# A change to a kernel

A Trainium2 kernel in raw Bass. Each change is traced through the code before it is run; then its result is given, and at the end why.

## The inputs

From the reference program:

~~~python
D_MODEL = 1024
BATCH = 1
SEQ = 2048
DEPTH = 1
CHUNK = 64
Q_BLOCK = 128
A_HEADS = 4
A_DH = D_MODEL // 16
B_HEADS = 8
B_DH = D_MODEL // 16
IDX_HEADS = 16
IDX_DH = 64
TOPK_MAX = 256
D_FF = 4 * D_MODEL
EPS = 1e-6
D_MIX = A_HEADS * 2 * A_DH + B_HEADS * B_DH
IN_SIZES = (A_HEADS * 2 * A_DH, A_HEADS * 2 * A_DH, A_HEADS * 2 * A_DH,
            B_HEADS * B_DH, B_DH, B_DH,
            IDX_HEADS * IDX_DH, IDX_DH, IDX_HEADS)
N_IN = sum(IN_SIZES)
kernel_name = "hybrid_diffattn_dsa_adaln_block"
_drawn_inputs = setup_inputs
def setup_inputs(seed: int = 0) -> dict:
    key = jax.random.key(seed)
    ks = jax.random.split(key, 16)
    nrm = jax.random.normal
    f32 = jnp.float32
    return {
        "x": nrm(ks[0], (BATCH, SEQ, D_MODEL), f32),
        "c": nrm(ks[1], (BATCH, D_MODEL), f32),
        "norm1_g": 1.0 + 0.02 * nrm(ks[2], (DEPTH, D_MODEL), f32),
        "norm2_g": 1.0 + 0.02 * nrm(ks[3], (DEPTH, D_MODEL), f32),
        "w_ada": nrm(ks[4], (DEPTH, D_MODEL, 6 * D_MODEL), f32) * D_MODEL ** -0.5,
        "b_ada": 0.02 * nrm(ks[5], (DEPTH, 6 * D_MODEL), f32),
        "w_in": nrm(ks[6], (DEPTH, D_MODEL, N_IN), f32) * D_MODEL ** -0.5,
        "lam_q1": 0.1 * nrm(ks[7], (DEPTH, A_DH), f32),
        "lam_k1": 0.1 * nrm(ks[8], (DEPTH, A_DH), f32),
        "lam_q2": 0.1 * nrm(ks[9], (DEPTH, A_DH), f32),
        "lam_k2": 0.1 * nrm(ks[10], (DEPTH, A_DH), f32),
        "subln_g": 1.0 + 0.02 * nrm(ks[11], (DEPTH, 2 * A_DH), f32),
        "w_out": nrm(ks[12], (DEPTH, D_MIX, D_MODEL), f32) * D_MIX ** -0.5,
        "w_ff1": nrm(ks[13], (DEPTH, D_MODEL, D_FF), f32) * D_MODEL ** -0.5,
        "w_ff2": nrm(ks[14], (DEPTH, D_FF, D_MODEL), f32) * D_FF ** -0.5,
        "final_g": 1.0 + 0.02 * nrm(ks[15], (D_MODEL,), f32),
    }
def setup_inputs(seed=0):
    import zlib
    import numpy as np
    out = dict(_drawn_inputs(seed))
    spreads = {}
    factors = {'norm2_g': 10.555,
     'lam_q1': 37.576,
     'lam_k1': 59.432,
     'lam_q2': 33.307,
     'lam_k2': 53.107,
     'subln_g': 7.725,
     'final_g': 7.947}
    for name, (base, spread) in spreads.items():
        noise = np.random.default_rng([zlib.crc32(name.encode()), seed]).standard_normal(out[name].shape)
        drawn = base * np.exp(spread * noise) if base else spread * noise
        out[name] = __import__('jax').numpy.asarray(drawn.astype(out[name].dtype))
    for name, factor in factors.items():
        out[name] = (out[name] * factor).astype(out[name].dtype)
    return out
~~~

## The kernel

This version passes the check below. Parts that the changes do not touch are left out, as marked.

~~~python
import math
from contextlib import ExitStack
import concourse.bass as bass
from concourse import mybir
F32 = mybir.dt.float32
F32R = mybir.dt.float32r
I32 = mybir.dt.int32
U8 = mybir.dt.uint8
I8 = mybir.dt.int8
ALU = mybir.AluOpType
ACT = mybir.ActivationFunctionType
AX = mybir.AxisListType
P = 128
SEQ = 2048
DM = 1024
KT = DM // P
FF = 4 * DM
NB = SEQ // P
GT = 512
NG = SEQ // GT
DH = 64
A_HEADS, B_HEADS, I_HEADS = 4, 8, 16
N_IN = 3280
CT = (N_IN + P - 1) // P
LAST_COLS = N_IN - (CT - 1) * P
R_AQ, R_AK, R_AV, R_BQ, R_BK, R_BV, R_IQ, R_IK, R_IW = 0, 512, 1024, 1536, 2048, 2112, 2176, 3200, 3264
# ... lines 27 to 33 left out
TOPK_ROUNDS = 24
SHIFT_EXP = -12.0 * math.log(2.0)
SCH = 1024
QU = 3
# ... lines 38 to 41 left out
INDEX_TILES = list(range(R_IQ // P, CT))
SPLIT = 12
def bc(ap, n=P):
    return ap.partition_broadcast(n)
class Scratch:
    def __init__(self, nc):
        def t(name, shape):
            return nc.dram_tensor("dram_" + name, shape, F32, kind="Internal").ap()
        self.proj_hi = t("proj_hi", [CT * P, SEQ])
# ... lines 51 to 57 stand in the diff
        self.h2 = t("h2", [SEQ, DM])
        self.aop = t("aop", [7, FF // 2, SEQ // 2])
# ... lines 60 to 62 left out
        def sb(name, shape, dt=F32):
            return ctx.enter_context(nc.sbuf_tensor(name, shape, dt))
        self.ident = sb("ident", [P, P])
        self.cols = sb("cols", [P, 4, KT])
        self.neg_lam = sb("neg_lam", [P, 1])
def index_projection(nc, keep, scr, x, w_in, ht_hi, ht_lo, xt_first, ada_first, lamt, w_early, c, norm1_g, norm2_g, w_ada, b_ada,
# ... lines 69 to 78 left out
    TG = GT // P
    EV = 2
    WS = 3
    PB = 3
# ... lines 83 to 88 left out
    with ExitStack() as ctx:
        def sb(name, shape, dt=F32):
            return ctx.enter_context(nc.sbuf_tensor(name, shape, dt))
        def sem(name):
            return ctx.enter_context(nc.semaphore(name))
# ... lines 94 to 111 left out
        w_hi = sb("w_hi", [P, WS, KT, P], F32R)
        w_lo = sb("w_lo", [P, WS, KT, P], F32R)
        ev_hi = sb("ev_hi", [P, EV, GT], F32R)
        ev_lo = sb("ev_lo", [P, EV, GT], F32R)
        scale = sb("scale", [P, 1])
        tps = ctx.enter_context(nc.psum_tensor("tps", [P, 4, GT], F32))
        ps = ctx.enter_context(nc.psum_tensor("ps", [P, PB, GT], F32))
# ... lines 119 to 133 left out
        s_wlo = sem("s_w_lo")
        s_mm = sem("s_products")
        s_ehi = sem("s_evac_hi")
        s_elo = sem("s_evac_lo")
        s_st = [sem(f"s_stored{n}") for n in range(EV)]
# ... lines 139 to 144 left out
        s_id = sem("s_ident")
# ... lines 146 to 150 left out
        s_vt = sem("s_vectors_turned")
# ... lines 152 to 172 left out
        with nc.Block(no_gpsimd_drain=True) as block:
# ... lines 174 to 211 left out
            def _(sp):
                sp.dma_start(ccol[:], c.rearrange("o (p k) -> p (o k)", k=KT)).then_inc(s_c, 16)
                for at, e in enumerate(FIRST_CHUNKS):
                    if at == 2:
                        sp.dma_start(xt(0)[:], x_view[0]).then_inc(s_x[0], 16)
                    for h in range(2):
                        sp.dma_start(ada_in(at, h), ada_view[:, h * KH:(h + 1) * KH, e * GT:(e + 1) * GT]
                                     ).then_inc(s_ada[at][h], 16)
                for i in (1, 2):
                    tile = INDEX_TILES[i]
                    sp.dma_start(raw(i), w_view[:, :, tile * P:(tile + 1) * P]).then_inc(s_we[i - 1], 16)
                sp.dma_start(xt(1)[:], x_view[1]).then_inc(s_x[1], 16)
                for n, (i, g) in enumerate(order):
                    if n % EARLY == 0 and n // EARLY + 2 < NG:
                        sp.wait_ge(s_tp, KT * (n // EARLY + 1))
                        sp.dma_start(xt(n // EARLY)[:], x_view[n // EARLY + 2]).then_inc(s_x[n // EARLY % 2], 16)
                    sp.wait_ge(s_elo, n + 1)
                    row = INDEX_TILES[i] * P
                    for part, dst in ((ev_hi, scr.proj_hi), (ev_lo, scr.proj_lo)):
                        sp.dma_start(dst[row:row + P, g * GT:(g + 1) * GT],
                                     part[:, n % EV, :].bitcast(F32)).then_inc(s_st[n % EV], 16)
                sp.wait_ge(s_gr, 1)
                sp.dma_start(scr.gates.rearrange("n (k p) -> (n k) p", p=P), grow[:]).then_inc(s_gate, 16)
                for slot in range(EV):
                    sp.wait_ge(s_st[slot], 32 * (len(order) // EV))
                sp.wait_ge(s_gate, 16)
# ... lines 238 to 454 left out
            def _(pe):
# ... lines 456 to 493 left out
                for n, (i, g) in enumerate(order):
# ... lines 495 to 500 left out
                    if i < EARLY:
                        if g == 0:
                            pe.wait_ge(s_wlo, i + 1)
                        unit(n, i, g)
                        part = i - 1 if g == 0 else i
                        if g + 1 < NG and part in (0, 1):
                            turn(g + 1, part)
# ... lines 508 to 515 stand in the diff
        self.kind, self.engine, self.cost, self.key = kind, engine, cost, key
        self.after, self.end, self.of = list(after), None, None
        self.block, self.k, self.head, self.c = (fields.get(x) for x in ("block", "k", "head", "c"))
# ... lines 519 to 524 stand in the diff
        streams[stream].append(job)
        return job
    freed, n = [], 0
    for k, b in enumerate(range(2, NB)):
# ... lines 529 to 548 left out
        for r in range(TOPK_ROUNDS):
# ... lines 550 to 553 left out
            last = put(chain, Step("judge", "DVE", 0.4, where, [last], block=b, k=k, r=r, on_act=on_act,
                                   last=(r + 1) % 8 == 7))
# ... lines 556 to 574 stand in the diff
                mm.of = put("evac_lo", Step("evac_lo", "DVE", 0.75, 50 + where, [evac], tile=tile, g=g, n=m))
                mm.of.n_lo = n_lo
# ... lines 577 to 580 left out
    plan, at = [], {name: 0 for name in streams}
# ... lines 582 to 585 left out
        after = list(job.after)
# ... lines 587 to 612 left out
        _, name, job, begin = best
        at[name] += 1
        job.end = clock[job.engine] = begin + job.cost
# ... lines 616 to 620 left out
    for job in plan:
        if job.kind in ("start", "judge"):
            marks[job.k % 2] += 1
        if job.kind in ("start", "judge", "count", "mask"):
            job.marks = marks[job.k % 2]
    return plan, streams
def indexing(nc, keep, scr, w_in, ht_hi, ht_lo):
    w_view = w_in[0].rearrange("(k p) e -> p k e", p=P)
    plan, streams = indexing_plan()
    units = []
    for job in streams["index"]:
        if job.unit == len(units):
# ... lines 633 to 639 stand in the diff
        def sem(name):
            return ctx.enter_context(nc.semaphore(name))
# ... lines 642 to 645 left out
        ident_r = sb("ident_r", [I_HEADS, I_HEADS], F32R)
# ... lines 647 to 651 left out
        w_hi = sb("r_w_hi", [P, 2, KT, P], F32R)
        w_lo = sb("r_w_lo", [P, 2, KT, P], F32R)
        ev_hi = sb("r_ev_hi", [P, 2, GT], F32R)
        ev_lo = sb("r_ev_lo", [P, 2, GT], F32R)
        scale = sb("r_scale", [P, len(REST_TILES)])
        steps = sb("steps", [P, 2, TOPK_ROUNDS])
        tk = sb("tk", [P, 2, 8])
        sps = ctx.enter_context(nc.psum_tensor("isps", [P, 2, SCH], F32))
        ps = ctx.enter_context(nc.psum_tensor("r_ps", [P, 4, GT], F32))
        s_k = sem("s_ki_in")
        s_iwt = sem("s_iw_in")
        s_id = sem("s_ident_r")
# ... lines 664 to 672 left out
        s_mst = [sem(f"s_mask_stored{n}") for n in range(2)]
        s_kept = [sem(f"s_rank_kept{n}") for n in range(3)]
# ... lines 675 to 677 left out
        s_wlo = sem("s_rest_w_lo")
        s_mm = sem("s_rest_products")
        s_ehi = sem("s_rest_evac_hi")
        s_elo = sem("s_rest_evac_lo")
        s_st = [sem(f"s_rest_stored{n}") for n in range(2)]
        s_sc = sem("s_rest_scales")
        TK_NT, TK_N, TK_G, TK_R, TK_LO, TK_HI, TK_NEED, TK_T = range(8)
        with nc.Block(no_gpsimd_drain=True) as block:
            @block.sync
            def _(sp):
                def load_unit(n):
                    b, head, _ = units[n]
                    if n >= IQU:
                        sp.wait_ge(s_qk, units[n - IQU][2])
                    row = R_IQ + head * DH
                    for dst, src in ((q_hi, scr.proj_hi), (q_lo, scr.proj_lo)):
                        view = src[row:row + 2 * DH, b * P:(b + 1) * P].rearrange("(m p) q -> p m q", p=DH)
                        for r in range(2):
                            sp.dma_start(dst[r * DH:(r + 1) * DH, n % IQU].bitcast(F32), view).then_inc(s_q[n % IQU], 16)
                load_unit(0)
                for r, src in enumerate((scr.proj_hi, scr.proj_lo)):
                    sp.dma_start(ki[r * DH:(r + 1) * DH].bitcast(F32), src[R_IK:R_IK + DH, :]).then_inc(s_k, 16)
                for dst, src in ((w_hi, scr.proj_hi), (w_lo, scr.proj_lo)):
                    sp.dma_start(dst[0:I_HEADS].rearrange("h s k c -> h (s k c)").bitcast(F32),
                                 src[R_IW:R_IW + I_HEADS, :]).then_inc(s_iwt, 16)
                for n in range(1, len(units)):
                    load_unit(n)
            @block.gpsimd
            def _(pool):
                def load_w(i):
                    tile = REST_TILES[i]
                    if i:
                        pool.wait_ge(s_wlo, i)
                    pool.dma_start(w_raw[:], w_view[:, :, tile * P:(tile + 1) * P]).then_inc(s_w, 16)
                load_w(0)
# ... lines 713 to 723 stand in the diff
                        for part, dst in ((ev_hi, scr.proj_hi), (ev_lo, scr.proj_lo)):
                            pool.dma_start(dst[job.tile * P:(job.tile + 1) * P, job.g * GT:(job.g + 1) * GT],
                                           part[:, job.n % 2, :].bitcast(F32)).then_inc(s_st[job.n % 2], 16)
# ... lines 727 to 732 left out
                    elif job.kind == "keep":
                        pool.wait_ge(s_acc, job.n)
                        length = P * (job.block + 1)
                        pool.dma_start(scr.ranks[job.block - SPLIT, :, 0:length],
                                       ranks[job.k % 3][:, 0:length]).then_inc(s_kept[job.k % 3], 16)
# ... lines 738 to 748 stand in the diff
                pe.wait_ge(s_iwt, 32)
                for n in range(2, NB):
# ... lines 751 to 756 left out
                for job in plan:
                    if job.kind == "score":
# ... lines 759 to 765 left out
                        for a in range(0, job.width, GT):
                            b = min(a + GT, job.width)
                            for part, q in enumerate((q_hi, q_lo)):
                                mm = nc.tensor.matmul(sps[:, job.n % 2, a:b], q[:, job.unit % IQU, job.head % 2, :],
                                                      ki[:, job.c * SCH + a:job.c * SCH + b],
                                                      start=part == 0, stop=part == 1)
# ... lines 772 to 792 stand in the diff
            def _(act):
                nc.scalar.activation(ident_r[:], keep.ident[0:I_HEADS, 0:I_HEADS], ACT.Copy).then_inc(s_id, 1)
                for job in plan:
                    if job.kind == "relu":
                        act.wait_ge(s_qk, job.n + 1)
                        if job.n >= 2:
                            act.wait_ge(s_acc, job.n - 1)
                        nc.scalar.activation(spare[:, job.n % 2, 0:job.width], sps[:, job.n % 2, 0:job.width],
                                             ACT.Relu).then_inc(s_relu, 1)
                    elif job.kind == "count" and job.on_act:
                        length, q = P * (job.block + 1), job.k % 2
                        act.wait_ge(s_thr[q], job.marks)
                        if job.r == 0 and job.k >= 2:
                            act.wait_ge(s_mst[q], 16 * (job.k // 2))
                        nc.scalar.activation(below[:, q, 0:length].bitcast(I8), ranks[job.k % 3][:, 0:length], ACT.Sign,
                                             bias=tk[:, q, TK_NT:TK_NT + 1],
                                             accum_out=tk[:, q, TK_N:TK_N + 1]).then_inc(s_cnt[q], 1)
                    elif job.kind == "split":
                        act.wait_ge(s_w, 16 * (job.n + 1))
# ... lines 812 to 830 stand in the diff
                step = [0]
# ... lines 832 to 848 left out
                for job in plan:
# ... lines 850 to 919 left out
                    elif job.kind == "lo":
                        dve.wait_ge(s_whi, job.n + 1)
                        nc.vector.tensor_tensor(w_lo[:, job.n % 2], w_raw[:], w_hi[:, job.n % 2].bitcast(F32),
                                                ALU.subtract).then_inc(s_wlo, 1)
# ... lines 924 to 989 stand in the diff
RING = 4
def output_mlp(nc, keep, scr, late, block, done, x, subln_g, w_out, w_ff1, w_ff2, final_g, out):
# ... lines 992 to 994 left out
    HF = FF // 2
# ... lines 996 to 999 left out
    PAIRS = HF // (2 * P)
# ... lines 1001 to 1004 left out
    with ExitStack() as ctx:
        def sb(name, shape, dt=F32):
            return ctx.enter_context(nc.sbuf_tensor(name, shape, dt))
        def sem(name):
            return late.enter_context(nc.semaphore(name))
        with ExitStack() as one:
            def sb1(name, shape, dt=F32):
                return one.enter_context(nc.sbuf_tensor(name, shape, dt))
# ... lines 1013 to 1066 left out
        s_in = [sem(f"s_mix_in{n}") for n in range(2)]
# ... lines 1068 to 1128 left out
        def steps(eng, step, weights=None, early=None):
# ... lines 1130 to 1768 left out
            def add(ii, t):
                dve.wait_ge(c_bk, NT * ii + t + 1)
                def from_bank(dst, src, done=False):
                    ins = nc.vector.tensor_tensor(total[:, dst, t, :], ps[:, t], total[:, src, t, :], ALU.add)
                    if done:
                        ins.then_inc(c_ev, 1)
                if ii == 1:
                    dve.wait_ge(c_x, t + 1)
                    from_bank(B_Z, B_X, True)
                elif ii == 2:
                    from_bank(B_Y, B_X)
                    dve.wait_ge(c_ev, t + 1)
                    from_bank(B_Z, B_Z, True)
                elif ii == 3:
                    from_bank(B_X, B_X, True)
                elif ii == 4:
                    dve.wait_ge(c_ev, NT + t + 1)
                    from_bank(B_W, B_Z)
                    from_bank(B_Y, B_Y, True)
                elif ii == 5:
                    dve.wait_ge(c_pa, t + 1)
                    from_bank(B_Z, B_Z, True)
                elif ii == 6:
                    dve.wait_ge(c_pa, NT + t + 1)
                    from_bank(B_Y, B_Y, True)
# ... lines 1794 to 1949 left out
    def __init__(self, kind, engine, cost, key, group=None, after=(), score=None, **fields):
        self.kind, self.engine, self.cost, self.key, self.group = kind, engine, cost, key, group
        self.after, self.score, self.end = list(after), score, None
        self.n = self.relu = self.turn = self.read = self.marks = self.n_unit = None
        self.what, self.block, self.head = fields.get("what"), fields.get("block"), fields.get("head")
# ... lines 1955 to 1957 left out
        self.r, self.first, self.tiles = fields.get("r"), fields.get("first"), fields.get("tiles")
        self.of, self.pv, self.on_act = fields.get("of"), fields.get("pv"), fields.get("on_act")
        self.slot, self.reader = fields.get("slot"), None
class Group:
    def __init__(self, block, g, n):
        self.block, self.g, self.n, self.sparse, self.heads, self.tiles = block, g, n, g >= 2, [], block + 1
# ... lines 1964 to 1971 left out
    units, groups, masks, reads = 0, [], {}, {}
    last_read = last_combine = None
    def add(stream, job):
        streams[stream].append(job)
        return job
# ... lines 1977 to 1980 left out
    kept, last = {}, None
    for i in range(SPLIT, NB):
        length, size, where = P * (i + 1), P * (i + 1) / SCH, 6 * i - 18.0
# ... lines 1984 to 1994 left out
        kept[i] = add("keep", Job("keep", "Q", 4.0, where, None, [last], block=i, length=length))
# ... lines 1996 to 2070 left out
    for job in streams["turned"]:
        job.reader = reader[job.slot - PT] if job.slot >= PT else None
    return streams
def attention_plan():
    streams = attention_streams()
    plan, by_number, turns = [], [], []
    clock = dict(PE=0.0, ACT=0.0, DVE=0.0, Q=0.0)
    unit_of, unit_left, unit_end = {}, [], []
    at = {name: 0 for name in streams}
    total = {}
    for job in streams["score"]:
# ... lines 2082 to 2084 left out
        after = list(job.after)
# ... lines 2086 to 2095 left out
        elif job.kind in ("turn", "back") and len(turns) >= TR:
            after.append(turns[-TR].of)
        elif job.kind in ("turned", "backed"):
# ... lines 2099 to 2123 left out
        _, name, job, begin = best
        at[name] += 1
        job.end = clock[job.engine] = begin + job.cost
# ... lines 2127 to 2135 left out
        elif job.kind in ("turn", "back"):
            job.turn = len(turns)
            turns.append(job)
        elif job.kind in ("turned", "backed"):
# ... lines 2140 to 2143 left out
    for job in plan:
        if job.kind in ("start", "judge"):
            marks += 1
        if job.kind in ("start", "judge", "count", "mask"):
# ... lines 2148 to 2162 left out
        if job.kind in ("combine", "sums"):
# ... lines 2164 to 2166 left out
    for job in plan:
        if job.kind == "turn":
# ... lines 2169 to 2175 stand in the diff
    for job in plan:
        if job.kind == "score" and job.n_unit > seen:
            seen = job.n_unit
            row = {"sparse": R_BQ, "map1": R_AQ}[job.what]
            head = job.head * (2 if job.what == "map1" else 1)
# ... lines 2181 to 2186 stand in the diff
        def sem(name):
            return late.enter_context(nc.semaphore(name))
# ... lines 2189 to 2195 left out
        ka = sb("ka", [P, 2 * A_HEADS, SEQ], F32R)
# ... lines 2197 to 2204 left out
        steps = sb("steps2", [P, TOPK_ROUNDS])
        tk = sb("tk2", [P, 8])
        stat = sb("stat", [P, 8, 4])
        rinv = sb("rinv", [P, 8])
        fac = sb("fac", [P, 2])
# ... lines 2210 to 2216 stand in the diff
        s_negm = sem("s_maxima")
        s_exp = sem("s_exps")
# ... lines 2219 to 2224 left out
        s_mst = sem("s_mix_stored")
# ... lines 2226 to 2230 left out
        s_id = sem("s_stacked")
        s_rank = sem("s_rank_in")
        s_thr = sem("s_threshold")
        s_cnt = sem("s_counted")
# ... lines 2235 to 2240 stand in the diff
                row, b, _ = units[n]
                if n >= QU:
                    sp.wait_ge(s_qk, units[n - QU][2])
                for dst, src in ((q_hi, scr.proj_hi), (q_lo, scr.proj_lo)):
                    view = src[row:row + 4 * DH, b * P:(b + 1) * P].rearrange("(m p) q -> p m q", p=DH)
                    for r in range(2):
# ... lines 2247 to 2281 stand in the diff
                if job.kind == "fetch":
                    if job.block > SPLIT:
                        pool.wait_ge(s_mask, job.block - SPLIT)
# ... lines 2285 to 2293 left out
                elif job.kind == "backed" or job.kind == "out" and not g.sparse:
# ... lines 2295 to 2298 left out
                        pool.wait_ge(s_oe, g.n + 1)
                        col, width = g.g * 2 * P, 2 * P
# ... lines 2301 to 2306 stand in the diff
                    length = P * (asked + 1)
                    pool.dma_start(chosen[:, 0:length],
                                   scr.masks[asked, :, 0:length]).then_inc(s_cl, 16)
                    asked += 1
            assert asked == NB
# ... lines 2312 to 2321 stand in the diff
                    if unit > seen:
                        seen = unit
                        pe.wait_ge(s_q[unit % QU], 64 * (unit // QU + 1))
# ... lines 2325 to 2335 stand in the diff
                                                  keys[:, job.c * SCH + a:job.c * SCH + b],
                                                  start=n == 0, stop=n == 1)
                    mm.then_inc(s_qk, 1)
# ... lines 2339 to 2354 left out
                elif job.kind == "pv":
                    g = job.group
                    pe.wait_ge(s_te, job.of.turn + 1)
                    if job.first == 0 and g.n:
                        pe.wait_ge(s_oe, g.n)
# ... lines 2360 to 2365 stand in the diff
                                                  pt[:, slot, at * 2 * P:(at + 1) * 2 * P],
# ... lines 2367 to 2376 left out
                elif job.kind == "back":
# ... lines 2378 to 2385 left out
                                              start=True, stop=True)
# ... lines 2387 to 2392 stand in the diff
            for job in plan:
# ... lines 2394 to 2399 left out
                elif job.kind == "count" and job.on_act:
                    act.wait_ge(s_thr, job.marks)
                    nc.scalar.activation(tie[:, 0:job.length].bitcast(I8), rank[:, 0:job.length], ACT.Sign,
                                         bias=tk[:, TK_NT:TK_NT + 1],
                                         accum_out=tk[:, TK_N:TK_N + 1]).then_inc(s_cnt, 1)
                elif job.kind == "turned":
                    act.wait_ge(s_t, job.of.turn + 1)
                    if job.reader:
                        act.wait_ge(s_pv, job.reader.pv + 1)
                    width = job.tiles * 2 * P
                    nc.scalar.activation(pt[:, job.slot % PT, 0:width], tps[:, job.of.turn % TR, 0:width],
                                         ACT.Copy).then_inc(s_te, 1)
# ... lines 2412 to 2437 left out
        def _(dve):
# ... lines 2439 to 2453 left out
            for job in plan:
# ... lines 2455 to 2511 left out
                elif job.kind == "bias":
# ... lines 2513 to 2515 left out
                    else:
                        dve.wait_ge(s_cl, 16 * (b - SPLIT + 1))
                    nc.vector.scalar_tensor_tensor(out=bias[:, b % 2, 0:n], in0=chosen[:, 0:n], scalar=-BIG,
# ... lines 2519 to 2524 stand in the diff
                        if job.what == "map2":
# ... lines 2526 to 2565 left out
        stores = [job.group.block for job in plan
                  if job.kind == "backed" or job.kind == "out" and not job.group.sparse]
# ... lines 2568 to 2577 left out
        self.s_mst, self.first_mix, self.mix = s_mst, first_mix, mix
def hybrid_block(nc, x, c, norm1_g, norm2_g, w_ada, b_ada, w_in, lam_q1, lam_k1, lam_q2, lam_k2,
                 subln_g, w_out, w_ff1, w_ff2, final_g, out):
    scr = Scratch(nc)
    with ExitStack() as ctx:
        keep = Keep(nc, ctx)
        first = nc.free_semaphores[0]
        with ExitStack() as over:
            over.enter_context(nc.sbuf_tensor("first_high_group", [P, KT, GT], F32))
            w_early = over.enter_context(nc.sbuf_tensor("w_early", [P, 2, KT, P], F32))
            over.enter_context(nc.sbuf_tensor("before_last_group", [P, 2 * KT * GT - 2 * KT * P - 4 * DH], F32))
            lamt = over.enter_context(nc.sbuf_tensor("lamt", [P, 4, DH], F32))
            xt_first = over.enter_context(nc.sbuf_tensor("xt_first", [P, GT // P, DM], F32))
            over.enter_context(nc.sbuf_tensor("first_low_group", [P, KT, GT], F32))
            ada_first = over.enter_context(nc.sbuf_tensor("ada_first", [P, 3, KT, GT], F32))
        with ExitStack() as inner:
            ht_hi = inner.enter_context(nc.sbuf_tensor("ht_hi", [P, NG, KT, GT], F32R))
# ... lines 2595 to 2608 stand in the diff
def kernel(**inputs):
# ... lines 2610 to 2622 left out
~~~

## The check

Each version is built for the chip and then run in the instruction-level simulator with its race detector on. The run must end, and the outputs must be finite and agree with the reference within bounds. A version can fail by a data race, a semaphore race, a deadlock, NaN or inf, wrong values, a read of memory that it has not written, or a refusal by the build. The simulator fills memory that was never written with NaN and refuses most reads of bytes that still belong to an earlier tile.

## Change 1, to the kernel above

~~~diff
--- before.py
+++ after.py
@@ -51,7 +51,7 @@
         self.proj_lo = t("proj_lo", [CT * P, SEQ])
         self.gates = t("gates", [2, DM])
         self.mix = t("mix", [SEQ, DM])
-        self.av = t("av", [A_HEADS * 2 * DH, SEQ])
+        self.av = t("av", [SEQ, A_HEADS * 2 * DH])
         self.masks = nc.dram_tensor("dram_masks", [NB, P, SEQ], U8, kind="Internal").ap()
         self.ranks = t("ranks", [NB - SPLIT, P, SEQ])
         self.x1 = t("x1", [SEQ, DM])
@@ -508,8 +508,10 @@
                     else:
                         pe.wait_ge(s_wlo, i + 1)
                         unit(n, i, g)
-REST_TILES = list(range(INDEX_TILES[0]))
-FULL_TILES = range(R_AV // P, R_AV // P + 4)
+VALUE_TILES = list(range(R_AV // P, R_AV // P + 4))
+OTHER_TILES = [tile for tile in range(R_IQ // P) if tile not in VALUE_TILES]
+REST_TILES = OTHER_TILES[0:4] + VALUE_TILES + OTHER_TILES[4:]
+PAIRS = [n for n in range(len(REST_TILES)) if REST_TILES[n] in VALUE_TILES[0::2]]
 IQU = 2
 class Step:
     def __init__(self, kind, engine, cost, key, after=(), **fields):
@@ -519,6 +521,8 @@
         self.width, self.unit, self.r, self.on_act = (fields.get(x) for x in ("width", "unit", "r", "on_act"))
         self.n, self.tile, self.g, self.part = (fields.get(x) for x in ("n", "tile", "g", "part"))
         self.chunks, self.last, self.marks, self.n_lo = fields.get("chunks"), fields.get("last"), None, None
+def read_through(i):
+    return 4 * (i + (2 if i in PAIRS else 1))
 def indexing_streams():
     streams = dict(index=[], relu=[], add=[], chain0=[], chain1=[], keep=[], split=[], lo=[], mm=[], evac=[], evac_lo=[])
     def put(stream, job):
@@ -556,19 +560,24 @@
         freed.append(put(chain, Step("mask", "DVE", 1.2 + 6.6 * size, k + 1.5, [last], block=b, k=k)))
     units = []
     n_lo = 0
+    los = {}
     for i, tile in enumerate(REST_TILES):
-        before = [units[4 * (i - 1) - 1]] if i >= 2 else []
+        before = ([units[read_through(i - 2) - 1]] if i >= 2 else []) + ([los[i - 1]] if i - 1 in los else [])
         split = put("split", Step("split", "ACT", 1.05, 100 + i - 1.5, before, tile=tile, n=i))
-        lo = put("lo", Step("lo", "DVE", 1.25, 100 + i - 1.5, [split], tile=tile, n=i))
-        for g in range(NG):
-            m = 4 * i + g
-            full = tile in FULL_TILES
-            where = 100 + i + g / NG
+        los[i] = put("lo", Step("lo", "DVE", 1.25, 100 + i - 1.5, [split], tile=tile, n=i))
+        if i in PAIRS:
+            continue
+        first, weights = (i - 1, [los[i - 1], los[i]]) if i - 1 in PAIRS else (i, [los[i]] if i in los else [])
+        steps = 4 * (i + 1 - first)
+        for g in range(steps):
+            m = 4 * first + g
+            full = tile in VALUE_TILES
+            where = 100 + first + 4 * g / steps / NG * (i + 1 - first)
             for k in range(KT):
-                mm = put("mm", Step("mm", "PE", 0.68, where + k / 40, [lo] + ([units[m - 4].of] if m >= 4 else []),
-                                    tile=tile, g=g, part=k, n=m))
+                mm = put("mm", Step("mm", "PE", 0.68, where + k / 40, weights + ([units[m - 4].of] if m >= 4 else []),
+                                    tile=REST_TILES[first], g=g, part=k, n=m))
             evac = put("evac", Step("evac", "ACT", 0.6, 50 + where, [mm] + ([units[m - 2].of] if m >= 2 else []),
-                                    tile=tile, g=g, n=m))
+                                    tile=REST_TILES[first], g=g, n=m))
             mm.of = evac
             if not full:
                 n_lo += 1
@@ -633,7 +642,8 @@
             units.append([job.block, job.head, 0])
         units[job.unit][2] = job.n + 1
     evacs = streams["evac"]
-    stores = [sum(1 if e.tile in FULL_TILES else 2 for e in evacs[:n + 1] if e.n % 2 == n % 2) for n in range(len(evacs))]
+    last_stores = []
+    stores = [sum(1 if e.tile in VALUE_TILES else 2 for e in evacs[:n + 1] if e.n % 2 == n % 2) for n in range(len(evacs))]
     with ExitStack() as ctx:
         def sb(name, shape, dt=F32):
             return ctx.enter_context(nc.sbuf_tensor(name, shape, dt))
@@ -713,11 +723,13 @@
                 stored = [0, 0]
                 kept = [0, 0, 0]
                 for job in plan:
-                    if job.kind == "evac" and job.tile in FULL_TILES:
+                    if job.kind == "evac" and job.tile in VALUE_TILES:
                         pool.wait_ge(s_ehi, job.n + 1)
-                        row = (job.tile - FULL_TILES[0]) * P
-                        pool.dma_start(scr.av[row:row + P, job.g * GT:(job.g + 1) * GT],
-                                       ev_hi[:, job.n % 2, :].bitcast(F32)).then_inc(s_st[job.n % 2], 16)
+                        row = (job.tile - VALUE_TILES[0]) * P
+                        tok = slice(job.g * 2 * P, (job.g + 1) * 2 * P)
+                        pool.dma_start(scr.av[tok, row:row + 2 * P].rearrange("(t p) e -> p t e", p=P),
+                                       ev_hi[:, job.n % 2, :].bitcast(F32).rearrange("p (t e) -> p t e", t=2)
+                                       ).then_inc(s_st[job.n % 2], 16)
                         stored[job.n % 2] += 1
                     elif job.kind == "evac_lo":
                         pool.wait_ge(s_elo, job.n_lo)
@@ -738,11 +750,9 @@
                         kept[job.k % 3] += 1
                     if job.kind == "lo" and job.n + 1 < len(REST_TILES):
                         load_w(job.n + 1)
-                for n in range(2):
-                    pool.wait_ge(s_st[n], 16 * stored[n])
-                    pool.wait_ge(s_mst[n], 16 * ((SPLIT - 2) // 2))
-                for n in range(3):
-                    pool.wait_ge(s_kept[n], 16 * kept[n])
+                last_stores.extend([(s_st[n], 16 * stored[n]) for n in range(2)])
+                last_stores.extend([(s_mst[n], 16 * ((SPLIT - 2) // 2)) for n in range(2)])
+                last_stores.extend([(s_kept[n], 16 * kept[n]) for n in range(3)])
             @block.tensor
             def _(pe):
                 pe.wait_ge(s_id, 1)
@@ -772,21 +782,32 @@
                         mm.then_inc(s_qk, 1)
                     elif job.kind == "mm":
                         i = job.n // 4
+                        first = i - 1 if i - 1 in PAIRS else i
                         if job.part == 0:
                             if job.g == 0:
-                                pe.wait_ge(s_wlo, i + 1)
+                                pe.wait_ge(s_wlo, i + (2 if i in PAIRS else 1))
                             if job.n == 0:
                                 pe.wait_ge(s_iw, 1)
                             if job.n >= 4:
                                 before = evacs[job.n - 4]
-                                if before.tile in FULL_TILES:
+                                if before.tile in VALUE_TILES:
                                     pe.wait_ge(s_ehi, job.n - 3)
                                 else:
                                     pe.wait_ge(s_elo, streams["mm"][before.n * KT + KT - 1].of.n_lo)
-                        for m, (a, b) in enumerate(((w_hi, ht_hi), (w_hi, ht_lo), (w_lo, ht_hi))):
-                            mm = nc.tensor.matmul(ps[:, job.n % 4, :], a[:, i % 2, job.part, :], b[:, job.g, job.part, :],
-                                                  start=job.part == 0 and m == 0, stop=job.part == KT - 1 and m == 2,
-                                                  skip_group_check=True)
+                        if first in PAIRS:
+                            t, g = job.part // 4, job.g * 2 * P // GT
+                            tok = slice((job.g * 2 + t) * P % GT, (job.g * 2 + t) * P % GT + P)
+                            for k in range(job.part % 4 * 2, job.part % 4 * 2 + 2):
+                                for m, (a, b) in enumerate(((ht_hi, w_hi), (ht_lo, w_hi), (ht_hi, w_lo))):
+                                    mm = nc.tensor.matmul(ps[:, job.n % 4, t * 2 * P:(t + 1) * 2 * P], a[:, g, k, tok],
+                                                          b[:, 0:2, k, :], start=k == 0 and m == 0,
+                                                          stop=k == KT - 1 and m == 2, skip_group_check=True)
+                        else:
+                            for m, (a, b) in enumerate(((w_hi, ht_hi), (w_hi, ht_lo), (w_lo, ht_hi))):
+                                mm = nc.tensor.matmul(ps[:, job.n % 4, :], a[:, i % 2, job.part, :],
+                                                      b[:, job.g, job.part, :],
+                                                      start=job.part == 0 and m == 0, stop=job.part == KT - 1 and m == 2,
+                                                      skip_group_check=True)
                         if job.part == KT - 1:
                             mm.then_inc(s_mm, 1)
             @block.scalar
@@ -812,19 +833,19 @@
                         if job.n == 0:
                             act.wait_ge(s_iwp, 1)
                         if job.n >= 2:
-                            act.wait_ge(s_mm, 4 * (job.n - 1))
+                            act.wait_ge(s_mm, read_through(job.n - 2))
                         nc.scalar.activation(w_hi[:, job.n % 2], w_raw[:], ACT.Copy).then_inc(s_whi, 1)
                     elif job.kind == "evac":
                         act.wait_ge(s_mm, job.n + 1)
                         if job.n >= 2:
                             act.wait_ge(s_st[job.n % 2], 16 * stores[job.n - 2])
-                        if job.tile in FULL_TILES:
+                        if job.tile in VALUE_TILES:
                             e = nc.scalar.activation(ev_hi[:, job.n % 2, :].bitcast(F32), ps[:, job.n % 4, :], ACT.Copy)
                         else:
                             if job.n == 0:
                                 act.wait_ge(s_sc, 2)
                             e = nc.scalar.activation(ev_hi[:, job.n % 2, :], ps[:, job.n % 4, :], ACT.Copy,
-                                                     scale=scale[:, job.n // 4:job.n // 4 + 1])
+                                                     scale=scale[:, job.tile:job.tile + 1])
                         e.then_inc(s_ehi, 1)
             @block.vector
             def _(dve):
@@ -924,66 +945,10 @@
                     elif job.kind == "evac_lo":
                         dve.wait_ge(s_ehi, job.n + 1)
                         nc.vector.scalar_tensor_tensor(out=ev_lo[:, job.n % 2, :], in0=ps[:, job.n % 4, :],
-                                                       scalar=scale[:, job.n // 4:job.n // 4 + 1],
+                                                       scalar=scale[:, job.tile:job.tile + 1],
                                                        in1=ev_hi[:, job.n % 2, :].bitcast(F32),
                                                        op0=ALU.mult, op1=ALU.subtract).then_inc(s_elo, 1)
-def values(nc, keep, scr, late, block, va, vb):
-    TG = GT // P
-    with ExitStack() as ctx:
-        def sb(name, shape, dt=F32):
-            return ctx.enter_context(nc.sbuf_tensor(name, shape, dt))
-        def sem(name):
-            return late.enter_context(nc.semaphore(name))
-        sb("before_bias", [P, 57, GT])
-        av = sb("av_t", [P, 2, 4, GT])
-        sb("two_rows_of_probs", [P, 2, SEQ])
-        bv = sb("bv_t", [DH, 2, 2, GT], F32R)
-        ident_r = sb("ident_v", [DH, DH], F32R)
-        ps = ctx.enter_context(nc.psum_tensor("v_psum", [P, 4, GT], F32))
-        ps2 = ctx.enter_context(nc.psum_tensor("w_psum", [P, 4, GT], F32))
-        s_in = [sem(f"s_v_in{n}") for n in range(2)]
-        s_id = sem("s_ident_r")
-        s_mm = sem("s_v_mm")
-        s_va = sem("s_va")
-        s_vb = sem("s_vb")
-        @block.sync
-        def _(sp):
-            for g in range(NG):
-                if g >= 2:
-                    sp.wait_ge(s_mm, (g - 1) * TG)
-                tok = slice(g * GT, (g + 1) * GT)
-                sp.dma_start(av[:, g % 2], scr.av[:, tok].rearrange("(c p) t -> p c t", p=P)).then_inc(s_in[g % 2], 16)
-                for part, src in enumerate((scr.proj_hi, scr.proj_lo)):
-                    sp.dma_start(bv[:, g % 2, part].bitcast(F32), src[R_BV:R_BV + DH, tok]).then_inc(s_in[g % 2], 16)
-        @block.scalar
-        def _(act):
-            nc.scalar.activation(ident_r[:], keep.ident[0:DH, 0:DH], ACT.Copy).then_inc(s_id, 1)
-            for n in range(NB):
-                act.wait_ge(s_mm, n + 1)
-                nc.scalar.activation(va[:, n, :], ps[:, n % 4, :], ACT.Copy).then_inc(s_va, 1)
-        @block.vector
-        def _(dve):
-            for n in range(NB):
-                dve.wait_ge(s_mm, n + 1)
-                nc.vector.tensor_copy(vb[:, n, :], ps2[:, n % 4, 0:DH]).then_inc(s_vb, 1)
-        @block.tensor
-        def _(pe):
-            pe.wait_ge(s_id, 1)
-            for n in range(NB):
-                g, t = n // TG, n % TG
-                if t == 0:
-                    pe.wait_ge(s_in[g % 2], 48 * (g // 2 + 1))
-                if n >= 4:
-                    pe.wait_ge(s_va, n - 3)
-                    pe.wait_ge(s_vb, n - 3)
-                tok = slice(t * P, (t + 1) * P)
-                for c in range(4):
-                    nc.tensor.transpose(ps[:, n % 4, c * P:(c + 1) * P], av[:, g % 2, c, tok], keep.ident[:])
-                for part in range(2):
-                    mm = nc.tensor.matmul(ps2[:, n % 4, 0:DH], bv[:, g % 2, part, tok], ident_r[:],
-                                          start=part == 0, stop=part == 1)
-                mm.then_inc(s_mm, 1)
-        return s_va, s_vb
+    return last_stores
 P_A11, P_S2, P_A12, P_S1, P_S3, P_S4, P_A22 = range(7)
 SETS = FF // 2 // P
 WOPS = 8
@@ -2169,7 +2134,7 @@
             for head in job.group.heads:
                 freed[head] = job.turn + 1
     return plan, by_number, freed
-def attention(nc, keep, scr, late, block, va, vb, s_va, s_vb, spent):
+def attention(nc, keep, scr, late, block, va, vb, last_stores, spent):
     plan, by_number, freed = attention_plan()
     units = []
     seen = -1
@@ -2181,6 +2146,9 @@
             units.append([row + head * DH, job.block, 0])
         if job.kind == "score":
             units[job.n_unit][2] = job.n + 1
+    TG = GT // P
+    turned_at = [min(job.n for job in by_number if job.what == "sparse" and job.block == b) for b in range(2)]
+    turned_tiles = [range(0, TG), range(TG, NB)]
     with ExitStack() as ctx:
         def sb(name, shape, dt=F32):
             return ctx.enter_context(nc.sbuf_tensor(name, shape, dt))
@@ -2210,7 +2178,14 @@
         sps = ctx.enter_context(nc.psum_tensor("sps", [P, 2, SCH], F32))
         tps = ctx.enter_context(nc.psum_tensor("tps2", [P, TR, GT], F32))
         ops = ctx.enter_context(nc.psum_tensor("ops2", [P, 2 * P], F32))
-        s_k = [sem(f"s_k_in{n}") for n in range(NG)]
+        s_first = [sem(f"s_first_k_in{n}") for n in range(2 * A_HEADS + 1)]
+        s_k = [sem(f"s_k_in{n}") for n in range(1, NG)]
+        s_va = [sem(f"s_va_in{n}") for n in range(NG)]
+        s_bv = [sem(f"s_bv_in{n}") for n in range(2)]
+        s_idv = sem("s_ident_v")
+        s_settled = sem("s_last_stores_over")
+        s_vt = sem("s_bv_turned")
+        s_vb = sem("s_vb")
         s_q = [sem(f"s_q_in{n}") for n in range(QU)]
         s_qk = sem("s_scores")
         s_sf = sem("s_scores_read")
@@ -2235,6 +2210,8 @@
         s_mask = sem("s_masked")
         s_kept = [sem(f"s_mask_kept{n}") for n in range(2)]
         TK_NT, TK_N, TK_G, TK_R, TK_LO, TK_HI, TK_NEED, TK_T = range(8)
+        ident_r = ka[0:DH, 4, GT:GT + DH]
+        bv = ((ka[0:DH, 5, GT:2 * GT], ka[0:DH, 5, 2 * GT:3 * GT]), (ka[0:DH, 6, GT:SEQ], ka[0:DH, 7, GT:SEQ]))
         @block.sync
         def _(sp):
             def load_unit(n):
@@ -2247,35 +2224,57 @@
                         sp.dma_start(dst[r * DH:(r + 1) * DH, n % QU].bitcast(F32), view).then_inc(s_q[n % QU], 16)
             places = [(ka[:, hm], R_AK + hm * DH) for hm in range(2 * A_HEADS)]
             places += [(kb, R_BK)]
-            def load_keys(dst, row, g):
+            def load_keys(dst, row, g, signal):
                 keys = slice(g * GT, (g + 1) * GT)
                 for r, src in enumerate((scr.proj_hi, scr.proj_lo)):
                     sp.dma_start(dst[r * DH:(r + 1) * DH, keys].bitcast(F32),
-                                 src[row:row + DH, keys]).then_inc(s_k[g], 16)
+                                 src[row:row + DH, keys]).then_inc(signal, 16)
+            def load_bv(n):
+                tok = slice(0, GT) if n == 0 else slice(GT, SEQ)
+                for part, src in enumerate((scr.proj_hi, scr.proj_lo)):
+                    sp.dma_start(bv[n][part].bitcast(F32), src[R_BV:R_BV + DH, tok]).then_inc(s_bv[n], 16)
             def load_chosen(b):
                 if b >= 3:
                     sp.wait_ge(s_bias, b - 2)
                 sp.dma_start(chosen[:, 0:P * (b + 1)], scr.masks[b, :, 0:P * (b + 1)]).then_inc(s_ch, 16)
             load_unit(0)
-            for dst, row in places:
-                load_keys(dst, row, 0)
+            for n in range(A_HEADS):
+                load_keys(*places[n], 0, s_first[n])
+            load_unit(1)
+            for n in range(A_HEADS, 2 * A_HEADS):
+                load_keys(*places[n], 0, s_first[n])
+            sp.wait_ge(s_settled, 1)
+            load_bv(0)
+            load_unit(2)
+            load_keys(*places[-1], 0, s_first[-1])
+            load_bv(1)
             load_chosen(2)
-            pieces = [(dst, row, g) for g in range(1, NG) for dst, row in places]
-            for n in range(1, len(units)):
+            pieces = [(n, dst, row, g) for g in range(1, NG) for n, (dst, row) in enumerate(places)]
+            for n in range(QU, len(units)):
                 load_unit(n)
-                if n <= len(pieces):
-                    load_keys(*pieces[n - 1])
+                if n - QU < len(pieces):
+                    place, dst, row, g = pieces[n - QU]
+                    if g == 1 and place == 4:
+                        sp.wait_ge(s_vt, 2)
+                    load_keys(dst, row, g, s_k[g - 1])
                 b = units[n][1]
                 if b >= 2 and b > units[n - 1][1] and b + 1 < SPLIT:
                     load_chosen(b + 1)
         @block.gpsimd
         def _(pool):
-            pool.dma_reset(spent)
-            pool.sem_clear(spent)
             nc.gpsimd.iota(second[:].bitcast(I32), pattern=[[1, SEQ]], base=P - SEQ - (P - 1),
                            channel_multiplier=0).then_inc(s_io, 1)
             nc.gpsimd.iota(probs[:, 0, 0:P].bitcast(I32), pattern=[[-1, P]], base=-(P - 1),
                            channel_multiplier=2).then_inc(s_io, 1)
+            for signal, count in last_stores:
+                pool.wait_ge(signal, count)
+            pool.sem_inc(s_settled, 1)
+            def load_values(g):
+                pool.dma_start(va[:, g * TG:(g + 1) * TG, :],
+                               scr.av[g * GT:(g + 1) * GT, :].rearrange("(n p) e -> p n e", p=P)).then_inc(s_va[g], 16)
+            load_values(0)
+            pool.dma_reset(spent)
+            pool.sem_clear(spent)
             biased, kept, outs, asked = 1, SPLIT - 1, 0, SPLIT
             for job in plan:
                 g = job.group
@@ -2301,6 +2300,8 @@
                     pool.dma_start(scr.mix[g.block * P:(g.block + 1) * P, col:col + width],
                                    mixst[:, 0:width]).then_inc(s_mst, 16)
                     outs += 1
+                    if outs % 4 == 0 and outs // 4 < NG:
+                        load_values(outs // 4)
                 if asked < NB and kept >= asked and biased >= asked - 1:
                     pool.wait_ge(s_bias, asked - 2)
                     pool.wait_ge(s_kept[asked % 2], 16 * ((asked - SPLIT) // 2 + 1))
@@ -2312,10 +2313,9 @@
         @block.tensor
         def _(pe):
             pe.wait_ge(s_id, 2)
-            pe.wait_ge(s_va, NB)
-            pe.wait_ge(s_vb, NB)
             seen = -1
-            groups = 0
+            groups = 1
+            first_places, valued = set(), 0
             for job in plan:
                 if job.kind == "score":
                     unit = job.n_unit
@@ -2325,11 +2325,27 @@
                     if job.n >= 2:
                         before = by_number[job.n - 2]
                         pe.wait_ge(s_sf, before.read)
+                    if job.n in turned_at:
+                        n = turned_at.index(job.n)
+                        if n == 0:
+                            pe.wait_ge(s_idv, 1)
+                        pe.wait_ge(s_bv[n], 32)
+                        for at in range(len(turned_tiles[n])):
+                            for part in range(2):
+                                mm = nc.tensor.matmul(sps[:, job.n % 2, at * DH:(at + 1) * DH],
+                                                      bv[n][part][:, at * P:(at + 1) * P], ident_r,
+                                                      start=part == 0, stop=part == 1)
+                        mm.then_inc(s_vt, 1)
+                        pe.wait_ge(s_vb, n + 1)
+                    place = 2 * A_HEADS if job.what == "sparse" else 2 * job.head + (job.what == "map2")
+                    if place not in first_places:
+                        first_places.add(place)
+                        pe.wait_ge(s_first[place], 32)
                     keys = kb if job.what == "sparse" else ka[:, 2 * job.head + (job.what == "map2"), :]
                     for a in range(0, job.width, GT):
                         b = min(a + GT, job.width)
                         if (job.c * SCH + a) // GT == groups:
-                            pe.wait_ge(s_k[groups], 16 * 2 * (2 * A_HEADS + 1))
+                            pe.wait_ge(s_k[groups - 1], 16 * 2 * (2 * A_HEADS + 1))
                             groups += 1
                         for n, q in enumerate((q_hi, q_lo)):
                             mm = nc.tensor.matmul(sps[:, job.n % 2, a:b], q[:, unit % QU, job.m, :],
@@ -2360,6 +2376,9 @@
                     for kk in range(job.tiles):
                         kt = job.first + kk
                         slot, at = (job.slot + kk // 2) % PT, kk % 2
+                        if kt // TG == valued:
+                            pe.wait_ge(s_va[valued], 16)
+                            valued += 1
                         if g.sparse:
                             half = kt % 2 * DH
                             mm = nc.tensor.matmul(ops[half:half + DH, 0:2 * P], vb[:, kt, :],
@@ -2387,6 +2406,8 @@
                     tr.then_inc(s_t, 1)
         @block.scalar
         def _(act):
+            nc.scalar.activation(ident_r, keep.ident[0:DH, 0:DH], ACT.Copy).then_inc(s_idv, 1)
+            act.wait_ge(s_settled, 1)
             for half in range(2):
                 rows = slice(half * DH, (half + 1) * DH)
                 nc.scalar.activation(stack[rows, :], keep.ident[rows, rows], ACT.Copy).then_inc(s_id, 1)
@@ -2519,6 +2540,12 @@
                                                    in1=table[:, SEQ - n:SEQ], op0=ALU.mult,
                                                    op1=ALU.min).then_inc(s_bias, 1)
                 elif job.kind == "read":
+                    if job.score.n in turned_at:
+                        n = turned_at.index(job.score.n)
+                        dve.wait_ge(s_vt, n + 1)
+                        tiles = turned_tiles[n]
+                        got = sps[:, job.score.n % 2, 0:len(tiles) * DH].rearrange("p (n d) -> p n d", d=DH)
+                        nc.vector.tensor_copy(vb[:, tiles[0]:tiles[-1] + 1, :], got).then_inc(s_vb, 1)
                     dve.wait_ge(s_qk, job.score.n + 1)
                     row = second if job.what == "map2" else probs[:, job.n_head % 4, :]
                     if job.c == 0:
@@ -2595,14 +2622,13 @@
             ht_lo = inner.enter_context(nc.sbuf_tensor("ht_lo", [P, NG, KT, GT], F32R))
             index_projection(nc, keep, scr, x, w_in, ht_hi, ht_lo, xt_first, ada_first, lamt, w_early, c, norm1_g, norm2_g, w_ada, b_ada,
                              lam_q1, lam_k1, lam_q2, lam_k2)
-            indexing(nc, keep, scr, w_in, ht_hi, ht_lo)
+            last_stores = indexing(nc, keep, scr, w_in, ht_hi, ht_lo)
         spent = range(first, nc.free_semaphores[0])
         with ExitStack() as late, nc.Block(no_gpsimd_drain=True) as block:
             with ExitStack() as inner:
                 va = inner.enter_context(nc.sbuf_tensor("va", [P, NB, 512], F32))
                 vb = inner.enter_context(nc.sbuf_tensor("vb", [P, NB, DH], F32))
-                s_va, s_vb = values(nc, keep, scr, late, block, va, vb)
-                done = attention(nc, keep, scr, late, block, va, vb, s_va, s_vb, spent)
+                done = attention(nc, keep, scr, late, block, va, vb, last_stores, spent)
             output_mlp(nc, keep, scr, late, block, done, x, subln_g, w_out, w_ff1, w_ff2, final_g, out)
 _INS = ["x", "c", "norm1_g", "norm2_g", "w_ada", "b_ada", "w_in", "lam_q1", "lam_k1", "lam_q2", "lam_k2",
         "subln_g", "w_out", "w_ff1", "w_ff2", "final_g"]
~~~

### Trace

1. The diff, hunk by hunk.
 - `scr.av` becomes token-major, [2048, 512].
 - `REST_TILES` is reordered. `PAIRS` and `read_through` are new.
 - The planner makes paired units of 8 steps.
 - Value stores write two token tiles of 256 columns.
 - The end-of-block store waits move into `last_stores`.
 - PE `mm` gains a branch with the operands swapped. ACT split waits on `read_through`. `scale` is indexed by tile.
 - `values` is removed with its waits.
 - `attention` gets `s_first`, a shorter `s_k`, `s_va[4]`, `s_bv`, `s_idv`, `s_settled`, `s_vt`, `s_vb`, and views `ident_r` and `bv` inside `ka`.
 - SP order, pool start, PE turning, ACT start and DVE `read` change.

2. Tile order. `R_IQ // P` = 17, so `REST_TILES` = 0..3, 8..11, 4..7, 12..16, and `PAIRS` = [4, 6]. `scale` has 17 columns. Before the change `job.n // 4` equalled the tile, so `scale[:, job.tile]` picks the same column. The local `PAIRS` in `output_mlp` shadows the new name only there.

3. Are the weight slots safe? For i=4 and 5 the slots are 0 and 1, and PE waits `s_wlo` >= 6. Split 5 waits `read_through(3)` = 16 and splits 6 and 7 wait 24. Splits 8 and 9 wait 32 and split 10 waits 36. Each is the last reader of the slot. Split 5 needs `los[4]`, which comes from the single `w_raw`. PE reads pair 4 only after both, and split 6 comes after that pair, so there is no cycle. In the planner `units[23]` exists once i=5 has run, assuming the omitted append is one per step.

4. Paired matmul. For n=16..23, `i` is 4 or 5 and `first` is 4 throughout. At g=5, part 6: t=1, token group 5*256//512 = 2, tok = 11*128 % 512 = 384..511, k = 4, 5. Stationary is ht [128,128] and moving is `b[:, 0:2, k, :]`, 256 columns; the output is 256 fp32. Both halves share a bank, but t=0 ends at part 3 before t=1 starts at part 4. The start at t=1 clears bits, not data, as the Trainium skill's PSUM page states. The output has one free dimension and the moving operand two with equal counts; the ISA takes patterns of its own for each, and no printed check forbids it.

5. Value store. Tile 8 gives columns 0:256 and tile 10 gives 256:512. g=0..7 covers tokens in steps of 256. Source (t e) and destination (t p) agree. Each such evac has one store, and `stores` counts one. Evac n waits for the stores of n-2, so the slot is free.

6. What is still in flight when indexing ends? Evacs are 0..67. Evac 66 and 67 waited for the stores of 64 and 65, so only tile 16, groups 2 and 3, may be open, besides masks and ranks. Tile 16 is rows 2048..2175, BK and BV. SP reads only AQ and AK rows before `s_settled`; kb and bv loads follow it. Masks and ranks are fetched after it as well. That closes the DRAM side.

7. SBUF sources in flight: does an early write land on `ev_hi`, `ev_lo`, `below` or `ranks`? These lie after ht_hi and ht_lo, that is, beyond 128 KiB. `va` and `vb` take 36 KiB and `ka` 64 KiB, so `ka` falls well inside the old ht space unless the omitted allocations before it are large. ACT writes `stack` only after `s_settled`. The two iotas write `second` and the head of `probs` earlier, and DVE's opening lines are omitted. Their addresses cannot be formed from what is printed. DVE reads of scores need PE, PE needs `s_id` 2, and ACT gives that after `s_settled`. The remainder stays a risk.

8. Semaphores. Pool waits every `last_stores` pair, increments `s_settled`, starts `load_values(0)` on a fresh semaphore, then resets and clears `spent`. All waits on the spent ones precede on pool or ended with the earlier block. `s_va[0]` is outside the range if allocation goes forward as it did. The change adds 22 and drops 10; the total is not printed.

9. Keys. `s_first[place]` gets two DMAs, 32. `s_k[g-1]` gets 18 DMAs, which matches 16*2*9, and `groups` starts at 1 with index `groups - 1`. Pieces go out at units 3..29. With 4 units per block, group 1 ends at unit 11 (needed at 16), group 2 at unit 20 (needed at 32), and group 3 at unit 29 (needed at 48).

10. Overwrite of `ident_r` and `bv`. Place 4 of g=1 goes at n=7, after `load_unit(7)`, and waits `s_vt` >= 2. The second turn happens at the first sparse score of block 1, whose unit is at most 7 and already issued. Places 5, 6 and 7 follow on SP. There is no cycle, and no write before the last read.

11. Turning in PSUM. n=0 writes 4*64 = 256 columns and n=1 writes 768. No 64-column piece crosses a 512 boundary. PE has waited `s_sf` for the slot. DVE copies after `s_vt`, and PE waits `s_vb` before scoring over it. `vb` tiles 0..3 serve blocks 0 to 3; tiles 4..15 arrive at block 1, before block 4 needs them.

12. Can the `s_vb` wait deadlock? PE stops at score n until DVE reaches read n. It would hang only if a DVE job planned before read n needed a PE job after score n. Read n needs score n to end, while a later PE job ends later and its evacuation later still. The planner's selection lines are omitted, but nothing printed places such a job there.

13. Values. `outs` reaches 4, 8 and 12 by about blocks 0, 1 and 2. PE first needs kt=4, 8 and 12 in blocks 4, 8 and 12. `s_va[valued]` reaches 16 by one DMA each. The layout (n p) e puts token n*128+p on partition p, as `va[:, kt]` needs.

14. Weighing. No printed line yields a fault. The riskiest new access is the early writing while the last stores still read SBUF; `pool.wait_ge(signal, count)` followed by `s_settled` closes it for SP's kb/bv loads and for ACT's `stack` writes. Behind it come the early iota and DVE writes (race) and the `s_vb` handshake (deadlock). The forecast is a pass.

Verdict before the run: it passes the check (chance of passing: 75 in 100).

### Result

The version passed the check. It also gave the right result on a Trainium2 chip.

## Why change 1 passed

A near version deadlocked:

~~~text
DeadlockException: Deadlock detected!
simulate(): machine quiescent with 17 timeline(s) still parked — deadlock:
  Core 0: ACT waits for PL, PL waits for ACT.
  The program has branches, so an instruction said to be still to come may never run.
  Core 0: ACT is stuck at I-7516 (EventSemaphore, just before kernel.py:837): s_rest_w_in (Sem170) is 112 and must be >= 128. PL I-2924 (DMACopy, kernel.py:721) would add 16, but comes 3 instructions after I-2918, where PL is stuck; 9 more instructions would add to it.
[cut]
~~~

From that version to this one:

~~~diff
--- before.py
+++ after.py
@@ -563,5 +563,5 @@
     los = {}
     for i, tile in enumerate(REST_TILES):
-        before = [units[read_through(i - 2) - 1]] if i >= 2 else []
+        before = ([units[read_through(i - 2) - 1]] if i >= 2 else []) + ([los[i - 1]] if i - 1 in los else [])
         split = put("split", Step("split", "ACT", 1.05, 100 + i - 1.5, before, tile=tile, n=i))
         los[i] = put("lo", Step("lo", "DVE", 1.25, 100 + i - 1.5, [split], tile=tile, n=i))
@@ -2408,4 +2408,5 @@
         def _(act):
             nc.scalar.activation(ident_r, keep.ident[0:DH, 0:DH], ACT.Copy).then_inc(s_idv, 1)
+            act.wait_ge(s_settled, 1)
             for half in range(2):
                 rows = slice(half * DH, (half + 1) * DH)
@@ -2424,6 +2425,4 @@
                                          accum_out=tk[:, TK_N:TK_N + 1]).then_inc(s_cnt, 1)
                 elif job.kind == "turned":
-                    if job.slot == 0:
-                        act.wait_ge(s_settled, 1)
                     act.wait_ge(s_t, job.of.turn + 1)
                     if job.reader:
~~~

Pool issues weight load 7 only after it has passed the job `lo` 6 in plan order: `if job.kind == "lo" and job.n + 1 < len(REST_TILES): load_w(job.n + 1)`. ACT's split 7 waits `s_w` >= 16*(7+1) = 128. To be safe, the plan should therefore hold `lo` 6 before split 7. Pairing weakens the product-based gate: splits 6 and 7 both wait for unit 23, since `read_through(4)` and `read_through(5)` are both 24. The term `([los[i - 1]] if i - 1 in los else [])` restores the order.

In the near version, which lacks that term, ACT is stuck with `s_rest_w_in` at 112, that is seven loads, numbers 0 to 6. The eighth comes from a Pool DMA behind Pool's own wait, and nine more would follow (8 to 16), so the stuck job is split 7. Likely the plan held split 7, then an evacuation of pair 4, then `lo` 6. Pool then waits in `pool.wait_ge(s_ehi, job.n + 1)` for an evacuation queued on ACT behind split 7. The message is cut before it names Pool's semaphore. The two versions also differ in where ACT waits for `s_settled`, but that wait stands in `attention`, after the place where ACT is stuck.

The rule comes from the code and the message: Pool, PE, ACT and DVE each walk one plan in order, so the plan must respect a load's place on Pool.

The trace in hindsight. The deciding place was step 3, which saw that split 5 needs `los[4]` but followed only that split. It listed "splits 6 and 7 wait 24" without asking whether split 7 could precede `lo` 6, the fault of the near version. The new dependency closes it.

The recounts hold: 24, 32 and 36 for the splits, 22 new and 10 dropped semaphores, pieces at units 3 to 29, 256 and 768 turned columns.

Steps 7, 8 and 12 rest on left-out lines: addresses, the semaphore total and the planner's choice. Step 13's "about blocks 0, 1 and 2" is an estimate. The pass settles these for the simulator, and the separate chip run gave the right result.

To carry over. When a change to a planned multi-engine kernel lets two single-buffer loads become ready at the same product count, check that the planner keeps each consumer after the job behind which its load is issued on the other queue.
